# A change to a kernel

A Trainium2 kernel in raw Bass. Each change is traced through the code before it is run; then its result is given, and at the end why.

## The inputs

From the reference program:

~~~python
D_MODEL = 1024
BATCH = 1
SEQ = 512
DEPTH = 2
GRID_W = 64
CTX_LEN = 256
N_MIXERS = 2
NORM_EPS = 1e-6
MLA_HEADS = 8
QK_NOPE = 128
QK_ROPE = 64
V_DIM = 128
Q_LORA = 256
KV_LORA = 128
MLA_WIDTH = MLA_HEADS * V_DIM
MLA_IN_WIDTH = Q_LORA + KV_LORA + QK_ROPE + MLA_WIDTH
ROPE_AXIS_DIM = QK_ROPE // 2
ROPE_THETA = 10000.0
Q_BLOCK = 128
FOURIER_WIDTH = D_MODEL
FOURIER_GROUPS = 8
FOURIER_GROUP_DIM = FOURIER_WIDTH // FOURIER_GROUPS
N_MLA_LAYERS = (DEPTH + 1) // 2
N_FOURIER_LAYERS = DEPTH // 2
ADA_STD = 0.5 * D_MODEL ** -0.5
DEPTH_2 = 1
MOBA_HEADS = 8
MOBA_HEAD_DIM = 64
MOBA_BLOCK = 256
MOBA_TOPK = 3
MOBA_Q_CHUNK = 32
GLA_HEADS = 4
GLA_DK = D_MODEL // 2 // GLA_HEADS
GLA_DV = D_MODEL // GLA_HEADS
GLA_GATE_RANK = 16
GLA_GATE_TAU = 16.0
GLA_CHUNK = 64
T5_BUCKETS = 32
T5_MAX_DIST = 128
D_FF = 4 * D_MODEL
EPS = 1e-6
MOBA_WIDTH = MOBA_HEADS * MOBA_HEAD_DIM
GLA_K_WIDTH = GLA_HEADS * GLA_DK
GLA_V_WIDTH = GLA_HEADS * GLA_DV
D_IN = sum(IN_SPLIT_SIZES)
def setup_inputs(seed=0):
    out = dict(first_inputs(seed))
    for name, value in second_inputs(seed + 1).items():
        if name != "x":
            out[name + "_2"] = value
    return out
def setup_inputs(seed=0):
    import zlib
    import numpy as np
    out = dict(_drawn_inputs(seed))
    spreads = {}
    factors = {'ctx': 7.263,
     'norm_g': 8.0,
     'b_ada': 3.451,
     'mla_g_qa': 8.0,
     'mla_g_kva': 8.0,
     'moba_q_norm_g_2': 8.0,
     'moba_k_norm_g_2': 8.0,
     'gla_gate_bias_2': 4.037,
     'gla_out_norm_g_2': 3.493,
     't5_bias_2': 3.232}
    for name, (base, spread) in spreads.items():
        noise = np.random.default_rng([zlib.crc32(name.encode()), seed]).standard_normal(out[name].shape)
        drawn = base * np.exp(spread * noise) if base else spread * noise
        out[name] = jnp.asarray(drawn.astype(out[name].dtype))
    for name, factor in factors.items():
        out[name] = (out[name] * factor).astype(out[name].dtype)
    return out
~~~

## The kernel

This version passes the check below. Parts that the changes do not touch are left out, as marked.

~~~python
import math
from contextlib import ExitStack
import numpy as np
import concourse.bass as bass
from concourse import mybir
P = 128
T = 512
TC = 256
TK = T + TC
D = 1024
KC = D // P
TT = T // P
# ... lines 13 to 16 left out
ROPE = 64
# ... lines 18 to 22 left out
HALF = T // 2
MH = 8
MD = 64
# ... lines 26 to 35 left out
A0, G1, HD, MO, FG, FZ, FO, MV, MK, MS, BM, GK, GG, BG, WO, FF = (
# ... lines 37 to 64 left out
    norm = 1.0 / math.sqrt(T * GROUP)
# ... lines 66 to 92 left out
def build(nc, d):
# ... lines 94 to 98 left out
    with ctx:
# ... lines 100 to 105 left out
        HT = at("residual", 0, [P, KC, T])
        UH = at("u_hi", 16, [P, KC, T], f32r)
        UL = at("u_lo", 32, [P, KC, T], f32r)
        RAW = at("w_raw", 48, [P, 2, KC * P])
        WH = at("w_hi", 56, [P, 4, KC * P], f32r)
        WL = at("w_lo", 72, [P, 4, KC * P], f32r)
        YH = at("y_hi", 88, [P, KC, T], f32r)
        YL = at("y_lo", 104, [P, KC, T], f32r)
        SG = at("gated", 120, [P, KC, T])
# ... lines 115 to 119 left out
        ONES = at("ones", 153, [P, P])
        COLS = at("cols", 153.5, [P, P])
        ADAL = [at(f"ada_lat{n}", 154 + 0.125 * n, [P, 24]) for n in range(2)]
        ADAC = at("ada_ctx", 154.25, [P, 16])
        MULL = [at(f"mul_lat{n}", 154.375 + 0.0625 * n, [P, KC]) for n in range(2)]
# ... lines 125 to 128 left out
        NMAX = at("neg_max", 154.75, [P, 4])
        PSUM_ = at("prob_sum", 154.8125, [P, 4])
        EPST = at("eps", 154.875, [P, 1])
# ... lines 132 to 134 left out
        RS = at("rstd", 156, [P, T])
        ACC = at("sq_sum", 158, [P, T])
        SQ = at("squares", 160, [P, 2, T])
        E = at("stage", 164, [P, 2, T])
        UCH = at("uc_hi", 88, [P, KC, TC], f32r)
        UCL = at("uc_lo", 96, [P, KC, TC], f32r)
# ... lines 141 to 143 left out
        XTOK = at("x_tok", 104, [P, TT, D])
# ... lines 145 to 148 left out
        JUNK = at("junk", 170, [P, D])
        CTOK = at("ctx_tok", 174, [P, TC // P, D])
# ... lines 151 to 173 left out
        DFH, DFL = at("dft_tok_hi", 168, [P, 8, HALF], f32r), at("dft_tok_lo", 176, [P, 8, HALF], f32r)
# ... lines 175 to 179 left out
        DFR = at("dft_tok_raw", 136, [P, 8, HALF])
# ... lines 181 to 206 left out
        AMH, AML = at("attn_hi", 201, [P, T], f32r), at("attn_lo", 203, [P, T], f32r)
        AMF = at("attn", 205, [P, T])
        EB, EN = at("exp_decay", 156, [P, T]), at("exp_growth", 158, [P, T])
        GVH, GVL = at("gv_hi", 88, [P, TT, T], f32r), at("gv_lo", 104, [P, TT, T], f32r)
        QDH = [at("qdec_hi0", 112, [P, T], f32r), at("qdec_hi1", 168, [P, T], f32r)]
        QDL = [at("qdec_lo0", 114, [P, T], f32r), at("qdec_lo1", 172, [P, T], f32r)]
        DEC = at("chunk_decay", 154.6875, [P, 2, NCH])
        GSIG = at("gate_gla_sb", 168, [P, KC, T])
        KIH, KIL = at("kinv_hi", 116, [P, T], f32r), at("kinv_lo", 118, [P, T], f32r)
# ... lines 216 to 221 stand in the diff
            return ap.bitcast(f32)
        raw_full = [sem(f"raw_full{s}") for s in range(2)]
        hi_done = sem("w_hi_done")
        lo_done = sem("w_lo_done")
        tile_done = sem("tile_done")
        s_vec = sem("vec_loaded")
        s_x = sem("x_loaded")
        s_ctx = sem("ctx_loaded")
        s_const = sem("const_loaded")
        mo_half = sem("attention_out_first_half")
# ... lines 232 to 261 left out
        norm = {k: sem(f"norm_{k}") for k in ("h", "sq", "acc", "ss", "sqrt", "rstd", "e", "hi", "lo")}
        HALVES = (slice(0, HALF), slice(HALF, T))
        N0 = 4 + 2 * 4
        def so_far(n, k):
            if n == 0:
                return 0
            first = {"acc": N0 + 2, "h": N0, "sq": N0, "ss": 2, "sqrt": 2, "rstd": 2}.get(k, 2 * KC)
            return first + {"acc": KC + 2, "ss": 1, "sqrt": 1, "rstd": 1}.get(k, KC) * (n - 1)
# ... lines 270 to 474 left out
        def _(pool):
            def split_lo(t0, i, j, per=4):
                pool.wait_ge(hi_done, tile_no(t0 + 1, i, j, per))
                pool.tensor_tensor(WL[:, j, :], RAW[:, j % 2, :], f(WH[:, j, :]), ALU.subtract).then_inc(lo_done, 1)
            def clear_sum(n):
                pool.memset(ACC[:, 0:T // 2], 0.0).then_inc(norm["acc"], 1)
                pool.memset(ACC[:, T // 2:T], 0.0).then_inc(norm["acc"], 1)
                pool.wait_ge(norm["acc"], so_far(n, "acc") + 2)
            def add_square(n, c, slot):
                pool.wait_ge(norm["sq"], so_far(n, "sq") + c + 1)
                pool.wait_ge(norm["acc"], so_far(n, "acc") + c + 2)
                pool.tensor_tensor(ACC[:], ACC[:], SQ[:, slot, :], ALU.add).then_inc(norm["acc"], 1)
# ... lines 487 to 493 left out
            def head_lo(h):
                pool.wait_ge(hi_done, HD + h + 1)
                pool.tensor_tensor(WL[:, h % 4, 0:768], RAW[:, h % 2, 0:768], f(WH[:, h % 4, 0:768]), ALU.subtract).then_inc(lo_done, 1)
# ... lines 497 to 501 left out
            def add_half_square(n, cols):
                pool.wait_ge(norm["sq"], n + 1)
                pool.wait_ge(norm["acc"], n + 2)
                pool.tensor_tensor(ACC[:, cols], ACC[:, cols], SQ[:, n % 2, cols], ALU.add).then_inc(norm["acc"], 1)
# ... lines 506 to 521 left out
            pool.wait_ge(norm["rstd"], 2)
# ... lines 523 to 525 left out
            with pool.Fori(0, 2) as i:
                for j in range(4):
# ... lines 528 to 530 left out
                    pool.tensor_tensor(ACC2[:], ACC2[:], E[:, j % 2, :], ALU.add).then_inc(s2_acc, 1)
# ... lines 532 to 568 left out
        def _(act):
            def split_hi(t0, i, j, per=4):
                act.wait_ge(raw_full[j % 2], raw_count(t0, i, j, per))
                act.activation(WH[:, j, :], RAW[:, j % 2, :], ACT.Copy).then_inc(hi_done, 1)
            act.wait_ge(cols_done, 1)
            for n in range(2):
                act.activation(CACT[:, :, n], COLS[:, 8 * n:8 * n + 8], ACT.Silu).then_inc(cact_done, 1)
# ... lines 576 to 582 left out
            act.activation(RSC[:, 0:TT], RSC[:, 0:TT], ACT.Sqrt, scale=1.0 / D, bias=EPST[:]).then_inc(row_ss, 1)
            for c in range(KC):
                act.wait_ge(x_t, c + 1)
                act.activation(HT[:, c, :], bank(c % 4), ACT.Copy).then_inc(x_copied, 1)
# ... lines 587 to 597 left out
            act.activation(RSC[:, TT:6], RSC[:, TT:6], ACT.Sqrt, scale=1.0 / D, bias=EPST[:]).then_inc(row_ss, 1)
# ... lines 599 to 604 left out
            for c in range(KC):
                act.activation(UH[:, c, :], XN[:, c, :], ACT.Identity, scale=MULL[0][:, c:c + 1], bias=ADAL[0][:, c:c + 1]).then_inc(u0_hi, 1)
            for c in range(KC):
                act.wait_ge(u0_e, KC + c + 1)
                act.activation(UCH[:, c, :], E[:, c % 2, 0:TC], ACT.Copy).then_inc(u0_hi, 1)
# ... lines 610 to 624 left out
            act.activation(RQ[:], bank(6), ACT.Sqrt, scale=1.0 / QL, bias=EPST[:]).then_inc(a_sqrt, 1)
            act.wait_ge(a_ss, 4)
            act.activation(RKV[:, 0:TC], bank(4, TC, TC), ACT.Sqrt, scale=1.0 / KVL, bias=EPST[:])
            act.activation(RKV[:, TC:TK], bank(7), ACT.Sqrt, scale=1.0 / KVL, bias=EPST[:]).then_inc(a_sqrt, 1)
            def head_hi(h):
                act.wait_ge(kv_raw[h % 2], 16 * (h // 2 + 2) if h % 2 else 32 * (h // 2 + 1))
                act.wait_ge(raw_full[h % 2], raw_count(HD, None, h))
                act.activation(WH[:, h % 4, 0:768], RAW[:, h % 2, 0:768], ACT.Copy).then_inc(hi_done, 1)
# ... lines 633 to 668 left out
            def exps(j, q):
                n = 4 * j + q
                act.wait_ge(s_max, n + 1)
                act.activation(PA[:, q % 2, :], PB[:, (4 + 2 * (q % 2)) * T:(4 + 2 * (q % 2)) * T + TK], ACT.Exp, scale=MLA_SCALE,
                               bias=NMAX[:, q % 2:q % 2 + 1], accum_out=PSUM_[:, q % 2:q % 2 + 1]).then_inc(s_exp, 1)
            def turned(j, q):
                n = 4 * j + q
                act.wait_ge(t_mm, n + 1)
                act.activation(PTH[:, :, q * P:(q + 1) * P], PB[:, 2 * T:2 * T + TK].rearrange("p (k n) -> p k n", n=P),
# ... lines 678 to 681 left out
            def output(j):
                act.wait_ge(o_e, j + 1)
                act.activation(UH[:, j, :], E[:, 1, :], ACT.Copy).then_inc(o_hi, 1)
# ... lines 685 to 689 left out
            for j in range(HEADS):
# ... lines 691 to 716 left out
                    head_hi(j + 3)
                elif j >= 5:
                    split_hi(MO, None, j - 5)
            unit(LAST, O_LAT)
            output(LAST)
            split_hi(MO, None, 3)
            act.activation(DUMMY[:, 0:1], EPST[:], ACT.Sqrt)
            def half_square(n, c, cols):
                act.wait_ge(norm["h"], n + 1)
                act.wait_ge(norm["acc"], n + 1)
# ... lines 727 to 737 stand in the diff
            for j in range(4):
                half_square(j, j, slice(0, T))
                split_hi(MO + 4, None, j)
# ... lines 741 to 751 stand in the diff
            act.wait_ge(s_dft, 80)
            act.activation(CDH[:], CDR[:], ACT.Copy).then_inc(df_hi, 1)
# ... lines 754 to 761 stand in the diff
                act.activation(SG[:, 4 + j, :], bank(j), ACT.Silu)
                split_hi(FZ, None, j)
            with act.Fori(0, 2) as i:
                def z_in(j):
                    act.wait_ge(tile_done, tile_no(FZ + 1, i, j))
                    if j >= 2:
                        act.wait_ge(z_fold, 4 * i + (j - 1))
                    act.activation(ZR[:, j % 2, :], bank(j), ACT.Copy).then_inc(z_raw, 1)
                    split_hi(FZ + 4, i, j)
                    act.wait_ge(z_fold, 4 * i + (j + 1))
                    act.activation(ZH[:, j % 2, :], ZF[:, j % 2, :], ACT.Copy).then_inc(z_hi, 1)
                def a_in(j):
                    act.wait_ge(d_mm, 4 * i + (j + 1))
                    act.activation(AH[:, j % 2, :], PB[:, 4 * T:6 * T], ACT.Copy).then_inc(d_hi, 1)
                def y_in(j):
                    act.wait_ge(f_e, 4 * i + (j + 1))
                    act.activation(YH[:, 4 * i + j, :], E[:, j % 2, :], ACT.Copy).then_inc(f_hi, 1)
# ... lines 779 to 791 left out
            with act.Fori(0, 2) as i:
                for j in range(4):
# ... lines 794 to 800 left out
                    act.activation(E[:, j % 2, :], HT[:, c, :], ACT.Square, scale=COLS[:, bass.ds(4 * i + (fg + j), 1)])
                    act.activation(SQ[:, j % 2, :], HT[:, c, :], ACT.Square).then_inc(norm["sq"], 1)
                    act.activation(XH[:, c, :], HT[:, c, :], ACT.Copy, scale=MULC[:, bass.ds(4 * i + j, 1)]).then_inc(norm["hi"], 1)
                    split_hi(FO + 4, i, j)
            act.wait_ge(s2_mix, 1)
            act.activation(RT[:], WM[:], ACT.Sqrt, scale=1.0 / D, bias=DUMMY[:, 1:2]).then_inc(r1_sqrt, 1)
            def key_tile_hi(j):
                act.wait_ge(tile_done, MV + j + 1)
                split_hi(MK, None, j)
            def unit_hi(c):
                act.wait_ge(u0_e, 2 * KC + c + 1)
                act.activation(UH[:, c, :], E[:, c % 2, :], ACT.Copy).then_inc(u0_hi, 1)
            def next_tile_hi(n):
                act.wait_ge(tile_done, MS + n - 3)
                split_hi(MS + n - n % 4, None, n % 4)
# ... lines 816 to 818 left out
            act.activation(RS[:], RS[:], ACT.Sqrt, scale=1.0 / D, bias=DUMMY[:, 1:2]).then_inc(norm["sqrt"], 1)
            act.activation(RS1[:], bank(1), ACT.Sqrt, scale=1.0 / D, bias=EPST[:]).then_inc(r1_sqrt, 1)
# ... lines 821 to 827 left out
            for m in range(TT):
                act.activation(VH[:, m, :], bank(4 + m), ACT.Copy, scale=RT[:, m:m + 1]).then_inc(v_hi, 1)
            for n in range(3):
                next_tile_hi(n)
            def key_root(m):
                act.wait_ge(k_sum, m + 1)
                act.activation(KS[:, m, :], KS[:, m, :], ACT.Sqrt, scale=1.0 / MD, bias=EW[:, m:m + 1]).then_inc(q_rt, 1)
# ... lines 835 to 844 left out
            def query_hi(p):
                act.activation(QH[p][:], bank(q_bank(p)), ACT.Copy, scale=QGAIN[:]).then_inc(q_hi, 1)
            def query_roots(p):
                act.wait_ge(q_ss, p // 2 + 1)
                act.activation(QR[:, p:p + 2, :, :], bank(q_sum_bank(p), 16).rearrange("p (a k n) -> p a k n", a=2, n=2), ACT.Sqrt,
                               scale=1.0 / MD, bias=EPST[:]).then_inc(q_rt, 1)
# ... lines 851 to 857 left out
            for p in range(4):
                act.wait_ge(k_t, p + 1)
                act.activation(KH[:, p, :], bank(p), ACT.Copy, scale=COLS[:, K_GAIN]).then_inc(q_hi, 1)
# ... lines 861 to 912 left out
            for h in range(GH):
                act.wait_ge(l_min, h + 1)
                act.activation(BT[:, h, :], bank(h), ACT.Abs, bias=COLS[:, gb + h:gb + h + 1]).then_inc(l_abs, 1)
            act.wait_ge(l_abs, GH)
            act.activation(BT[:], BT[:], ACT.Exp, scale=-1.0).then_inc(l_abs, 1)
            act.wait_ge(l_abs, GH + 1)
            act.activation(BT[:], BT[:], ACT.Ln, bias=1.0).then_inc(l_ln, 1)
            with act.Fori(0, 2) as i:
# ... lines 921 to 924 left out
                def decays(hh):
                    n = 2 * i + hh
                    act.activation(EB[:], BT[:, n, :], ACT.Exp, scale=1.0 / TAU).then_inc(g_ex, 1)
                    act.activation(EN[:], BT[:, n, :], ACT.Exp, scale=-1.0 / TAU).then_inc(g_ex, 1)
                    act.activation(DEC[:, hh, :].unsqueeze(2), BT[:, n, :].rearrange("p (n c) -> p n c", c=CH)[:, :, CH - 1:CH],
                                   ACT.Exp, scale=1.0 / TAU).then_inc(g_ex, 1)
                def operands(hh):
                    n = 2 * i + hh
                    act.wait_ge(g_e, 4 * i + (2 * hh + 1))
                    act.activation(QDH[hh][:], E[:, 0, :], ACT.Copy).then_inc(g_hi, 1)
# ... lines 935 to 937 left out
                    act.activation(KIH[:], E[:, 1, :], ACT.Copy).then_inc(g_hi, 1)
                    act.wait_ge(kd_d, n + 1)
                    act.activation(SQ[:, 0, :], SQ[:, 0, :], ACT.Exp, scale=1.0 / TAU).then_inc(kd_x, 1)
# ... lines 941 to 953 left out
                def out_gate(j, b):
                    act.wait_ge(tile_done, tile_no(GK + 9, i, j, 12))
                    act.activation(SG[:, 4 * i + j, :], bank(b), ACT.Copy).then_inc(y_s, 1)
                    split_hi(GK + 12, i, j, 12)
                def root_silu(hh):
# ... lines 959 to 962 left out
                    act.activation(E[:, 0, :], bank(4 if hh else 1), ACT.Sqrt, scale=1.0 / DV, bias=EPST[:]).then_inc(go_rt, 1)
                    act.activation(SG[:, bass.ds(4 * i + 2 * hh, 2), :], SG[:, bass.ds(4 * i + 2 * hh, 2), :], ACT.Silu).then_inc(g_si, 1)
# ... lines 965 to 990 left out
            for c in range(KC):
                act.wait_ge(y_e, c + 1)
                act.activation(YH[:, c, :], SG[:, c, :], ACT.Copy).then_inc(y_hi, 1)
# ... lines 994 to 998 left out
            with act.Fori(0, 2) as i:
                for j in range(4):
# ... lines 1001 to 1004 left out
                    act.activation(UH[:, c, :], E[:, j % 2, :], ACT.Copy).then_inc(x_hi, 1)
            with act.Fori(0, 2) as i:
                for j in range(4):
# ... lines 1008 to 1010 left out
                    act.activation(SQ[:, j % 2, :], HT[:, c, :], ACT.Square).then_inc(norm["sq"], 1)
                    act.activation(YH[:, c, :], HT[:, c, :], ACT.Copy, scale=COLS[:, bass.ds(4 * i + (ROW["norm2"] + j), 1)])\
                        .then_inc(norm["hi"], 1)
                    split_hi(WO + 4, i, j)
            root(2, 4)
            def quarter(i):
                t0 = FF + 48 * (i is None)
                at8 = lambda k: 24 + k if i is None else 8 * i + k
                for b in range(8):
# ... lines 1020 to 1023 left out
                    act.activation(E[:, b % 2, :], bank(j), ACT.Relu).then_inc(f_r, 1)
                    split_hi(t0 + (b // 4) * 4 + 4, i, j, 16)
                    act.wait_ge(f_r, at8(b + 1))
                    act.activation(UH[:, b, :], E[:, b % 2, :], ACT.Square).then_inc(f_sq, 1)
# ... lines 1028 to 1039 left out
        def _(v):
# ... lines 1041 to 1045 left out
            v.memset(ONES[:], 1.0).then_inc(ones_set, 1)
            v.memset(EPST[:], EPS).then_inc(ones_set, 1)
# ... lines 1048 to 1061 left out
            for c in range(KC):
                v.tensor_tensor(XN[:, c, :], HT[:, c, :], bank(3), ALU.mult).then_inc(xn_done, 1)
# ... lines 1064 to 1068 left out
            v.tensor_tensor(BROW[:], PB[:, 4 * T:4 * T + TOEP], MROW[:], ALU.add).then_inc(bias_row, 1)
# ... lines 1070 to 1079 left out
            for n in range(2 * KC + 1):
# ... lines 1081 to 1089 left out
                if n >= 1:
                    m = n - 1
                    c, lat = m % KC, m < KC
                    hi, lo = (UH, UL) if lat else (UCH, UCL)
                    v.wait_ge(u0_e, n)
                    v.wait_ge(u0_hi, n)
                    v.tensor_tensor(lo[:, c, :], E[:, m % 2, 0:T if lat else TC], f(hi[:, c, :]), ALU.subtract).then_inc(u0_lo, 1)
# ... lines 1097 to 1117 left out
            rotate(KP[:, TC:TK], bank(3), E[:, 0, :]).then_inc(a_n, 1)
# ... lines 1119 to 1129 left out
            for n, (lo, hi, src) in enumerate(((KPL, KPH, KP), (CQL, CQH, CQ), (CKL, CKH, CK))):
                v.wait_ge(a_hi, n + 1)
                v.tensor_tensor(lo[:], src[:], f(hi[:]), ALU.subtract).then_inc(a_lo, 1)
# ... lines 1133 to 1137 left out
            def unit(j, u):
# ... lines 1139 to 1144 left out
                elif u == ROPED:
                    hi, lo = slice(ROPE * par, ROPE * (par + 1)), slice(ROPE * (1 - par), ROPE * (2 - par))
                    v.tensor_tensor(QPS[lo, par, :], QPF[hi, :], f(QPS[hi, par, :]), ALU.subtract).then_inc(un_lo, 1)
# ... lines 1148 to 1153 left out
            def scale(j, q):
                n, par = 4 * j + q, q % 2
                v.wait_ge(s_exp, n + 1)
                link(v.reciprocal(PSUM_[:, 2 + par:3 + par], PSUM_[:, par:par + 1]))
                v.tensor_scalar(PA[:, par, :], PA[:, par, :], PSUM_[:, 2 + par:3 + par], None, ALU.mult).then_inc(s_scaled, 1)
            def turned(j, q):
                n = 4 * j + q
                v.wait_ge(t_hi, n + 1)
                v.tensor_tensor(PTL[:, :, q * P:(q + 1) * P], PB[:, 2 * T:2 * T + TK].rearrange("p (k n) -> p k n", n=P),
                                f(PTH[:, :, q * P:(q + 1) * P]), ALU.subtract).then_inc(t_lo, 1)
            def top(j, q):
                n, par = 4 * j + q, q % 2
                v.wait_ge(s_mm, n + 1)
                link(v.reduce_max(NMAX[:, 2 + par:3 + par], PB[:, (4 + 2 * par) * T:(4 + 2 * par) * T + TK], AX))
# ... lines 1168 to 1174 left out
            def output(j):
                v.wait_ge(tile_done, HD + j + 1)
                v.tensor_tensor(E[:, 1, :], out_bank(j), SG[:, j, :], ALU.mult).then_inc(o_e, 1)
            def output_lo(j):
                v.wait_ge(o_hi, j + 1)
                v.tensor_tensor(UL[:, j, :], E[:, 1, :], f(UH[:, j, :]), ALU.subtract).then_inc(o_lo, 1)
# ... lines 1181 to 1185 left out
            scale(0, 0)
            unit(0, TURNED)
            scale(0, 1)
            for j in range(HEADS):
# ... lines 1190 to 1202 left out
                scale(j, 2)
# ... lines 1204 to 1209 left out
                scale(j, 3)
# ... lines 1211 to 1215 left out
                if nxt:
                    scale(j + 1, 0)
                    top(j + 1, 1)
                turned(j, 3)
                if nxt:
                    scale(j + 1, 1)
            unit(LAST, O_LAT)
            output(LAST)
            output_lo(LAST)
            def rstd(n):
                v.wait_ge(norm["sqrt"], so_far(n, "sqrt") + 1)
                v.reciprocal(RS[:], RS[:]).then_inc(norm["rstd"], 1)
                v.wait_ge(norm["rstd"], so_far(n, "rstd") + 1)
            def attention_added(c, out, cols):
# ... lines 1230 to 1247 stand in the diff
                attention_added(c, bank(c, HALF), HALVES[1])
            for c in range(4):
                v.wait_ge(tile_done, MO + c + 1)
                attention_added(c, bank(c), slice(0, T))
            for c in range(4, KC):
                v.wait_ge(mo_half, c - 3)
# ... lines 1254 to 1273 stand in the diff
            v.wait_ge(df_hi, 1)
            v.tensor_tensor(CDL[:], CDR[:], f(CDH[:]), ALU.subtract).then_inc(df_lo, 1)
            v.wait_ge(df_hi, 2)
            v.tensor_tensor(DFL[:], DFR[:], f(DFH[:]), ALU.subtract).then_inc(df_lo, 1)
            v.wait_ge(ada_mm, 12)
            link(v.tensor_tensor(ADAL[1][:, 16:24], mod[:, 24:32, 0], COLS[:, b0 + 40:b0 + 48], ALU.add))
            with v.Fori(0, 2) as i:
                def z_in(j):
                    v.wait_ge(z_raw, 4 * i + (j + 1))
                    if j >= 2:
                        v.wait_ge(z_lo, 4 * i + (j - 1))
                    v.tensor_tensor(ZF[:, j % 2, 0:HALF], ZR[:, j % 2, 0:HALF], ZR[:, j % 2, HALF:T], ALU.add)
                    v.tensor_tensor(ZF[:, j % 2, HALF:T], ZR[:, j % 2, 0:HALF], ZR[:, j % 2, HALF:T], ALU.subtract).then_inc(z_fold, 1)
                    v.wait_ge(z_hi, 4 * i + (j + 1))
                    v.tensor_tensor(ZL[:, j % 2, :], ZF[:, j % 2, :], f(ZH[:, j % 2, :]), ALU.subtract).then_inc(z_lo, 1)
                def a_in(j):
                    v.wait_ge(d_hi, 4 * i + (j + 1))
                    v.tensor_tensor(AL[:, j % 2, :], PB[:, 4 * T:6 * T], f(AH[:, j % 2, :]), ALU.subtract).then_inc(d_lo, 1)
                def y_in(j):
# ... lines 1293 to 1296 left out
                    v.tensor_tensor(E[:, j % 2, :].rearrange(two, two=2), bank(6 + j % 2).rearrange("p (two t) -> p two t", two=2),
                                    SG[:, 4 * i + j, :].rearrange(two, two=2), ALU.mult).then_inc(f_e, 1)
                    v.wait_ge(f_hi, 4 * i + (j + 1))
                    v.tensor_tensor(YL[:, 4 * i + j, :], E[:, j % 2, :], f(YH[:, 4 * i + j, :]), ALU.subtract).then_inc(f_lo, 1)
# ... lines 1301 to 1315 left out
            with v.Fori(0, 2) as i:
                for j in range(4):
                    c = 4 * i + j
                    v.wait_ge(tile_done, tile_no(FO + 1, i, j))
                    v.scalar_tensor_tensor(HT[:, c, :], bank(j), ADAL[1][:, bass.ds(4 * i + (16 + j), 1)], HT[:, c, :], ALU.mult, ALU.add)\
                        .then_inc(norm["h"], 1)
                    v.wait_ge(norm["hi"], so_far(1, "hi") + c + 1)
                    v.scalar_tensor_tensor(XL[:, c, :], HT[:, c, :], MULC[:, bass.ds(4 * i + j, 1)], f(XH[:, c, :]), ALU.mult, ALU.subtract)\
                        .then_inc(norm["lo"], 1)
# ... lines 1325 to 1327 left out
            v.tensor_scalar(EW[:], WM[:], EPS / D, EPS ** 3, ALU.mult, ALU.add).then_inc(s2_mix, 1)
            v.wait_ge(r1_sqrt, 1)
            v.reciprocal(RT[:], RT[:]).then_inc(w_rstd, 1)
            v.wait_ge(norm["ss"], so_far(1, "ss") + 1)
            v.wait_ge(s2_ss, 2)
            link(v.tensor_copy(RS[:], bank(1)))
            v.scalar_tensor_tensor(RS[:], RS[:], EPS, bank(2), ALU.mult, ALU.add).then_inc(s2_mix, 1)
            rstd(1)
            for c in range(KC + 1):
                if c < KC:
                    if c >= 2:
                        v.wait_ge(u0_lo, 2 * KC + c - 1)
                    v.scalar_tensor_tensor(E[:, c % 2, :], HT[:, c, :], MULC[:, c:c + 1], RS[:], ALU.mult, ALU.mult).then_inc(u0_e, 1)
                if c >= 1:
                    m = c - 1
                    v.wait_ge(u0_hi, 2 * KC + c)
                    v.tensor_tensor(UL[:, m, :], E[:, m % 2, :], f(UH[:, m, :]), ALU.subtract).then_inc(u0_lo, 1)
# ... lines 1345 to 1348 left out
            link(v.reciprocal(RS1[:], RS1[:]))
            def final_gain(c0, c1):
                for c in range(c0, c1):
                    v.scalar_tensor_tensor(HT[:, c, :], HT[:, c, :], COLS[:, fg + c:fg + c + 1], RS1[:], ALU.mult, ALU.mult)
# ... lines 1353 to 1392 left out
            def scale(m, q):
# ... lines 1394 to 1449 left out
            with v.Fori(0, 2) as i:
                steps.loop(i, 2 * 7)
                def operands(hh):
                    n = 2 * i + hh
                    v.wait_ge(g_ex, 6 * i + (3 * hh + 1))
                    v.scalar_tensor_tensor(E[:, 0, :], GQK[:, hh, :], DK ** -0.5, EB[:], ALU.mult, ALU.mult).then_inc(g_e, 1)
                    v.wait_ge(g_ex, 6 * i + (3 * hh + 2))
                    v.tensor_tensor(E[:, 1, :], GQK[:, 2 + hh, :], EN[:], ALU.mult).then_inc(g_e, 1)
# ... lines 1458 to 1461 left out
                    v.tensor_tensor(QDL[hh][:], E[:, 0, :], f(QDH[hh][:]), ALU.subtract).then_inc(g_lo, 1)
                    v.wait_ge(g_hi, 4 * i + (2 * hh + 2))
                    v.tensor_tensor(KIL[:], E[:, 1, :], f(KIH[:]), ALU.subtract).then_inc(g_lo, 1)
# ... lines 1465 to 1488 left out
                def normed(hh):
# ... lines 1490 to 1494 left out
                    for x in range(2):
                        v.scalar_tensor_tensor(tmp[x], bank(2 + x), COLS[:, og + x:og + x + 1], E[:, 0, :], ALU.mult, ALU.mult).then_inc(on_done, 1)
                    v.wait_ge(on_done, 4 * i + (2 * hh + 3))
                    v.wait_ge(g_si, n + 1)
                    for x in range(2):
                        c = 4 * i + 2 * hh + x
                        v.tensor_tensor(SG[:, c, :], SG[:, c, :], tmp[x], ALU.mult).then_inc(y_e, 1)
# ... lines 1502 to 1519 left out
            for c in range(KC):
                v.wait_ge(y_hi, c + 1)
                v.tensor_tensor(YL[:, c, :], SG[:, c, :], f(YH[:, c, :]), ALU.subtract).then_inc(y_lo, 1)
            with v.Fori(0, 2) as i:
                steps.loop(i, 4)
                for j in range(4):
# ... lines 1526 to 1529 left out
                    v.tensor_tensor(E[:, j % 2, :], E[:, j % 2, :], MX[:, c, :], ALU.add).then_inc(x_e, 1)
                    v.wait_ge(x_hi, c + 1)
                    v.tensor_tensor(UL[:, c, :], E[:, j % 2, :], f(UH[:, c, :]), ALU.subtract).then_inc(x_lo, 1)
            steps.leave(2)
            with v.Fori(0, 2) as i:
                for j in range(4):
                    c = 4 * i + j
                    v.wait_ge(tile_done, tile_no(WO + 1, i, j))
                    v.tensor_tensor(HT[:, c, :], bank(j), HT[:, c, :], ALU.add).then_inc(norm["h"], 1)
                    v.wait_ge(norm["hi"], so_far(2, "hi") + c + 1)
                    v.scalar_tensor_tensor(YL[:, c, :], HT[:, c, :], COLS[:, bass.ds(4 * i + (ROW["norm2"] + j), 1)], f(YH[:, c, :]),
                                           ALU.mult, ALU.subtract).then_inc(norm["lo"], 1)
            rstd(2)
            link(v.tensor_tensor(RS[:], RS[:], RS[:], ALU.mult))
            def quarter(i):
                t0 = FF + 48 * (i is None)
                at8 = lambda k: 24 + k if i is None else 8 * i + k
                for b in range(8):
# ... lines 1548 to 1550 left out
                    v.tensor_tensor(UL[:, b, :], SQ[:, b % 2, :], f(UH[:, b, :]), ALU.subtract).then_inc(f_ylo, 1)
                for b in range(8):
                    v.wait_ge(tile_done, tile_no(t0 + 8 + (b // 4) * 4 + 1, i, b % 4, 16))
                    link(v.tensor_tensor(FTMP[:, b % 2, :], bank(b % 4), RS[:], ALU.mult))
                    v.tensor_tensor(HT[:, b, :], FTMP[:, b % 2, :], HT[:, b, :], ALU.add).then_inc(f_h, 1)
# ... lines 1556 to 1563 left out
        def _(pe):
            def three(out, ah, al, bh, bl, first, last):
                pe.matmul(out, ah, bh, start=first, stop=False)
                pe.matmul(out, ah, bl, start=False, stop=False)
                return pe.matmul(out, al, bh, start=False, stop=last)
            def wsl(w, j, k):
                return w[:, j, k * P:(k + 1) * P]
            def product(t, j, xh, xl, n=KC, ready=None, before=0):
                pe.wait_ge(lo_done, t + 1)
                for k in range(n):
                    if ready is not None:
                        pe.wait_ge(ready, before + (k + 1))
# ... lines 1576 to 1627 left out
            for j in range(4):
# ... lines 1629 to 1642 left out
                if j == 2:
                    for n in range(2):
                        pe.wait_ge(a_sq, n + 1)
                        pe.matmul(bank(6), ONES[:], SQ[:, n, :], start=n == 0, stop=n == 1).then_inc(a_ss, 1)
            pe.wait_ge(a_sq, 3)
            pe.matmul(bank(4, TC, TC), ONES[:], SQ[:, 1, 0:TC], start=True, stop=True).then_inc(a_ss, 1)
            pe.wait_ge(a_sq, 4)
            pe.matmul(bank(7), ONES[:], SQ[:, 0, :], start=True, stop=True).then_inc(a_ss, 1)
# ... lines 1651 to 1663 left out
            def unit(j, u):
# ... lines 1665 to 1680 left out
                if u == NOPED or u == ROPED:
                    for k in range(2):
                        mm = three(out, wq(WH, k, NOPE * u), wq(WL, k, NOPE * u), CQH[:, k, :], CQL[:, k, :], k == 0, k == 1)
                elif u == K_LAT:
                    mm = three(out, wk(WH), wk(WL), CKH[:, TC:TK], CKL[:, TC:TK], True, True)
                else:
                    mm = three(out, wk(WH), wk(WL), CKH[:, 0:TC], CKL[:, 0:TC], True, True)
                mm.then_inc(un_mm, 1)
            def scores(j, q):
# ... lines 1690 to 1695 left out
                for b, (k0, k1) in enumerate(((0, T), (T, TK))):
                    out = bank(4 + 2 * par + b, k1 - k0)
                    three(out, QNH[:, j % 2, s], QNL[:, j % 2, s], KNH[j % 2][:, k0:k1], KNL[j % 2][:, k0:k1], True, False)
                    pe.matmul(out, QPS[:, j % 2, s], KPH[:, k0:k1], start=False, stop=False)
                    mm = pe.matmul(out, QPS[:, j % 2, s], KPL[:, k0:k1], start=False, stop=True)
# ... lines 1701 to 1708 left out
            def weigh(j, q0=0, q1=4):
# ... lines 1710 to 1713 left out
                for k in range(TK // P):
                    mm = three(unit_out(j, O_LAT)[:, s], CTH[:, k, :], CTL[:, k, :], PTH[:, k, s], PTL[:, k, s], k == 0, k == TK // P - 1)
                if q1 == 4:
                    mm.then_inc(un_mm, 1)
            def output(j):
                pe.wait_ge(un_lo, unit_no(j, O_LAT) if j >= LAST - 1 else unit_no(j + 2, K_LAT))
                s = slice(512 + P, 512 + 2 * P)
                three(out_bank(j), WH[:, j % 4, s], WL[:, j % 4, s], OLH[:], OLL[:], True, True).then_inc(tile_done, 1)
# ... lines 1722 to 1752 left out
            weigh(LAST, 2, 3)
            weigh(LAST, 3, 4)
            for j in range(4):
                pe.wait_ge(lo_done, MO + j + 1)
                for k in range(KC):
                    if j == 0:
                        if k == 4:
                            output(LAST)
                        pe.wait_ge(o_lo, k + 1)
                    mm = three(bank(j), wsl(WH, j, k), wsl(WL, j, k), UH[:, k, :], UL[:, k, :], k == 0, k == KC - 1)
# ... lines 1763 to 1794 stand in the diff
                modulation(r)
            pe.wait_ge(s_mask, 16)
            pe.wait_ge(df_lo, 2)
            with pe.Fori(0, 2) as i:
                def dims(j):
                    pe.wait_ge(z_lo, 4 * i + (j + 1))
                    if j >= 1:
                        pe.wait_ge(d_lo, 4 * i + j)
                    for q in range(4):
                        s = slice(q * P, (q + 1) * P)
                        mm = three(bank(4, 2 * GROUP, 2 * GROUP * q), ZH[:, j % 2, s], ZL[:, j % 2, s], CDH[:], CDL[:], True, True)
                    mm.then_inc(d_mm, 1)
                def toks(j):
# ... lines 1808 to 1810 left out
                    for odd in range(2):
                        for k in range(4):
# ... lines 1813 to 1815 left out
                            mm = three(bank(6 + j % 2, HALF, HALF * odd), AH[:, j % 2, s], AL[:, j % 2, s],
                                       DFH[:, mat, :], DFL[:, mat, :], k == 0, k == 3)
                    mm.then_inc(f_mm, 1)
                def lin(j):
                    product(tile_no(FZ, i, j), j, UH, UL)
# ... lines 1821 to 1832 left out
            linear(FO, YH, YL, ready=f_lo)
            def rows_tile(t, j, b, ready=None):
                pe.wait_ge(lo_done, t + j + 1)
                for k in range(2):
                    if ready is not None:
                        pe.wait_ge(ready, so_far(1, "lo") + 2 * j + k + 1)
                    n = slice(k * T, (k + 1) * T)
                    for m in range(TT):
                        s = slice(m * P, (m + 1) * P)
                        mm = three(bank(b + m), XH[:, 2 * j + k, s], XL[:, 2 * j + k, s], WH[:, j, n], WL[:, j, n],
                                   2 * j + k == 0, 2 * j + k == KC - 1)
                mm.then_inc(tile_done, 1)
            rows_tile(MV, 0, 4, ready=norm["lo"])
            rows_tile(MV, 1, 4, ready=norm["lo"])
            pe.wait_ge(norm["acc"], so_far(1, "acc") + KC + 2)
            pe.wait_ge(s2_acc, KC + 1)
            for a, acc in enumerate((ACC, ACC2)):
                for m in range(TT):
                    mm = pe.matmul(bank(0, 2, 2 * (4 * a + m)), acc[:, m * P:(m + 1) * P], ONES[:, 0:2], start=True, stop=True)
            mm.then_inc(s2_ss, 1)
            sums(1, 1)
            pe.matmul(bank(2), ONES[:], ACC2[:], start=True, stop=True).then_inc(s2_ss, 1)
            rows_tile(MV, 2, 4, ready=norm["lo"])
            rows_tile(MV, 3, 4, ready=norm["lo"])
# ... lines 1857 to 1859 left out
            def tile(n, b, k0=0, k1=KC):
                if k0 == 0:
                    pe.wait_ge(lo_done, MS + n + 1)
                for k in range(k0, k1):
                    mm = three(bank(b), wsl(WH, n % 4, k), wsl(WL, n % 4, k), UH[:, k, :], UL[:, k, :], k == 0, k == KC - 1)
                if k1 == KC:
# ... lines 1866 to 2119 left out
~~~

## The check

Each version is built for the chip and then run in the instruction-level simulator with its race detector on. The run must end, and the outputs must be finite and agree with the reference within bounds. A version can fail by a data race, a semaphore race, a deadlock, NaN or inf, wrong values, a read of memory that it has not written, or a refusal by the build. The simulator fills memory that was never written with NaN and refuses most reads of bytes that still belong to an earlier tile. The race detector takes semaphore waits and drains, with what follows from them, as order. Queue order serves between TensorE's matmuls and transposes, except in the row-tile case below; on another engine it does not order a compute instruction's write after an earlier compute instruction's read, whatever the distance. It also counts as data races, when nothing orders them, two engines on one PSUM bank and 32-partition quadrant, reads included; two matmuls from different row tiles of one tiling mode into one bank and quadrant; and two Pool instructions in which different Q7 cores both read or both write the same 16 partitions, the cores being counted from each operand's start partition. A wait on an engine's compute instruction covers its earlier compute instructions. Most reads of SBUF or PSUM bytes last written under another tensor's name are refused, padding included.

## Change 1, to the kernel above

~~~diff
--- before.py
+++ after.py
@@ -216,6 +216,10 @@
         PB = ctx.enter_context(nc.psum_tensor("psum", [P, 8 * T], f32))
         def bank(b, n=T, o=0):
             return PB[:, b * T + o:b * T + o + n]
+        def norm_stage(h, c):
+            return E[:, c % 2, HALVES[1]] if h else bank(c % 3, HALF)
+        def norm_rstd(h):
+            return RS[:, HALVES[1]] if h else bank(3, HALF)
         def kv_bank(c):
             return bank(4 + 2 * (c % 2) + c // 4, DV, (c // 2) % 2 * DV)
         def f(ap):
@@ -727,11 +731,11 @@
                 act.activation(SQ[:, n % 2, cols], HT[:, c, cols], ACT.Square).then_inc(norm["sq"], 1)
             def half_root(h):
                 act.wait_ge(norm["ss"], h + 1)
-                act.activation(RS[:, HALVES[h]], bank(4 * h, HALF), ACT.Sqrt, scale=1.0 / D, bias=EPST[:]).then_inc(norm["sqrt"], 1)
+                act.activation(RS[:, HALVES[h]], bank(3, HALF), ACT.Sqrt, scale=1.0 / D, bias=EPST[:]).then_inc(norm["sqrt"], 1)
             def half_hi(h, c):
                 n = KC * h + c
                 act.wait_ge(norm["e"], n + 1)
-                act.activation(UH[:, c, HALVES[h]], E[:, n % 2, HALVES[h]], ACT.Identity, bias=ADAL[1][:, c:c + 1]).then_inc(norm["hi"], 1)
+                act.activation(UH[:, c, HALVES[h]], norm_stage(h, c), ACT.Identity, bias=ADAL[1][:, c:c + 1]).then_inc(norm["hi"], 1)
             def root(n, b):
                 act.wait_ge(norm["ss"], so_far(n, "ss") + 1)
                 act.activation(RS[:], bank(b), ACT.Sqrt, scale=1.0 / D, bias=EPST[:]).then_inc(norm["sqrt"], 1)
@@ -741,11 +745,13 @@
             for j in range(4):
                 half_square(4 + j, 4 + j, HALVES[0])
             half_root(0)
-            for j in range(4):
+            half_square(8, 4, HALVES[1])
+            split_hi(FG, None, 0)
+            for j, chunks in ((1, (0, 1, 2)), (2, (3, 4, 5)), (3, (6, 7))):
+                for c in chunks:
+                    half_hi(0, c)
                 half_square(8 + j, 4 + j, HALVES[1])
                 split_hi(FG, None, j)
-                for c in {0: (0,), 1: (1, 2, 3, 4), 2: (5, 6, 7)}.get(j, ()):
-                    half_hi(0, c)
             half_root(1)
             for c in range(KC):
                 half_hi(1, c)
@@ -754,8 +760,8 @@
             act.activation(DFH[:], DFR[:], ACT.Copy).then_inc(df_hi, 1)
             for j in range(4):
                 act.wait_ge(tile_done, FG + j + 1)
-                act.activation(SG[:, j, :].rearrange("p (a n) -> p a n", a=2),
-                               PB[:].rearrange("p (a n) -> p a n", a=2)[:, :, j * T:j * T + HALF], ACT.Silu)
+                act.activation(SG[:, j, HALVES[0]], bank(4 + j, HALF), ACT.Silu)
+                act.activation(SG[:, j, HALVES[1]], bank(j, HALF), ACT.Silu)
                 split_hi(FG + 4, None, j)
             for j in range(4):
                 act.wait_ge(tile_done, FG + 4 + j + 1)
@@ -1230,18 +1236,17 @@
                 v.scalar_tensor_tensor(HT[:, c, cols], out, ADAL[0][:, 16 + c:17 + c], HT[:, c, cols], ALU.mult, ALU.add).then_inc(norm["h"], 1)
             def half_rstd(h):
                 v.wait_ge(norm["sqrt"], h + 1)
-                v.reciprocal(RS[:, HALVES[h]], RS[:, HALVES[h]]).then_inc(norm["rstd"], 1)
+                v.reciprocal(norm_rstd(h), RS[:, HALVES[h]]).then_inc(norm["rstd"], 1)
                 v.wait_ge(norm["rstd"], h + 1)
             def half_e(h, c):
-                n = KC * h + c
-                if n >= 2:
-                    v.wait_ge(norm["lo"], n - 1)
-                v.scalar_tensor_tensor(E[:, n % 2, HALVES[h]], HT[:, c, HALVES[h]], MULL[1][:, c:c + 1], RS[:, HALVES[h]],
+                if c >= 3 - h:
+                    v.wait_ge(norm["lo"], KC * h + c - 2 + h)
+                v.scalar_tensor_tensor(norm_stage(h, c), HT[:, c, HALVES[h]], MULL[1][:, c:c + 1], norm_rstd(h),
                                        ALU.mult, ALU.mult).then_inc(norm["e"], 1)
             def half_lo(h, c):
                 n = KC * h + c
                 v.wait_ge(norm["hi"], n + 1)
-                v.scalar_tensor_tensor(UL[:, c, HALVES[h]], E[:, n % 2, HALVES[h]], ADAL[1][:, c:c + 1], f(UH[:, c, HALVES[h]]),
+                v.scalar_tensor_tensor(UL[:, c, HALVES[h]], norm_stage(h, c), ADAL[1][:, c:c + 1], f(UH[:, c, HALVES[h]]),
                                        ALU.add, ALU.subtract).then_inc(norm["lo"], 1)
             def second_half(c):
                 v.wait_ge(tile_done, MO + c + 1)
@@ -1254,20 +1259,21 @@
                 attention_added(c, bank(c - 4, HALF), HALVES[0])
             second_half(4)
             half_rstd(0)
-            for c in range(KC + 1):
-                if c < KC:
-                    half_e(0, c)
-                if c >= 1:
-                    half_lo(0, c - 1)
-                if c == 1 or c == 5:
-                    second_half(5 if c == 1 else 6)
+            half_e(0, 0)
+            half_e(0, 1)
+            for c in range(KC):
+                if c < KC - 2:
+                    half_e(0, c + 2)
+                half_lo(0, c)
+                if c == 0 or c == 3:
+                    second_half(5 if c == 0 else 6)
             second_half(7)
             half_rstd(1)
-            for c in range(KC + 1):
-                if c < KC:
-                    half_e(1, c)
-                if c >= 1:
-                    half_lo(1, c - 1)
+            half_e(1, 0)
+            for c in range(KC):
+                if c < KC - 1:
+                    half_e(1, c + 1)
+                half_lo(1, c)
             v.wait_ge(norm["lo"], 2 * KC)
             for r in range(6, 8):
                 modulation(r)
@@ -1763,32 +1769,35 @@
                 mm.then_inc(tile_done, 1)
             def half_sums(h):
                 pe.wait_ge(norm["acc"], 2 + 4 + 4 * (h + 1))
-                pe.matmul(bank(4 * h, HALF), ONES[:], ACC[:, HALVES[h]], start=True, stop=True).then_inc(norm["ss"], 1)
-            def half_tile(h, j, k0=0, k1=KC, ready=False):
+                pe.matmul(bank(3, HALF), ONES[:], ACC[:, HALVES[h]], start=True, stop=True).then_inc(norm["ss"], 1)
+            def half_tile(h, j, b, k0=0, k1=KC, ready=False):
                 for k in range(k0, k1):
                     if ready:
                         pe.wait_ge(norm["lo"], KC * h + k + 1)
-                    mm = three(bank(4 * h + j, HALF), wsl(WH, j, k), wsl(WL, j, k), UH[:, k, HALVES[h]], UL[:, k, HALVES[h]],
+                    mm = three(bank(b, HALF), wsl(WH, j, k), wsl(WL, j, k), UH[:, k, HALVES[h]], UL[:, k, HALVES[h]],
                                k == 0, k == KC - 1)
                 return mm
             for j in range(4):
                 pe.wait_ge(lo_done, MO + 4 + j + 1)
-                half_tile(0, j).then_inc(mo_half, 1)
-            half_tile(1, 0, 0, 6)
+                half_tile(0, j, j).then_inc(mo_half, 1)
+            half_tile(1, 0, 4, 0, 6)
             half_sums(0)
-            half_tile(1, 0, 6, KC).then_inc(tile_done, 1)
+            half_tile(1, 0, 4, 6, KC).then_inc(tile_done, 1)
             for j in range(1, 4):
-                half_tile(1, j).then_inc(tile_done, 1)
+                half_tile(1, j, 4 + j).then_inc(tile_done, 1)
             def sums(n, b):
                 pe.wait_ge(norm["acc"], so_far(n, "acc") + KC + 2)
                 pe.matmul(bank(b), ONES[:], ACC[:], start=True, stop=True).then_inc(norm["ss"], 1)
             for j in range(4):
                 pe.wait_ge(lo_done, FG + j + 1)
-                half_tile(0, j, ready=j == 0)
-                if j == 0:
+                if j == 1:
+                    half_tile(0, j, 4 + j, 0, 3)
                     half_sums(1)
-            for j in range(4):
-                half_tile(1, j, ready=j == 0).then_inc(tile_done, 1)
+                    half_tile(0, j, 4 + j, 3, KC)
+                else:
+                    half_tile(0, j, 4 + j, ready=j == 0)
+            for j in range(4):
+                half_tile(1, j, j, ready=j == 0).then_inc(tile_done, 1)
             for j in range(4):
                 product(FG + 4 + j, j, UH, UL)
             for r in range(6, 8):
~~~

### Trace

1. The diff, in order.
- New helpers: `norm_stage(h, c)` is PSUM bank c%3 (256 columns) for half 0 and `E[:, c % 2]` upper columns for half 1. `norm_rstd(h)` is bank 3 for half 0 and RS for half 1.
- ACT: `half_root` reads bank 3, and `half_hi` reads `norm_stage`.
- ACT: squares 8..11, FG splits and `half_hi(0, c)` are reordered.
- ACT: the gate Silu becomes two instructions, banks 4+j and j.
- Vector: `half_rstd`, `half_e` and `half_lo` use the helpers. The slot wait changes. Half 0 issues e two ahead, with `second_half(5)` and `(6)` moved.
- PE: `half_sums` goes to bank 3. `half_tile` takes a bank. FG half 0 uses banks 4..7 and half 1 banks 0..3. `half_sums(1)` moves inside FG tile 1.

2. Operand legality. `half_e(0, c)` takes HT (SBUF) and bank 3 and writes bank c%3 in f32. `half_lo(0, c)` takes bank c%3 and UH. Each has one PSUM tensor input, and the write is 4-byte. The Trainium skill's PSUM page allows one PSUM tensor input per Vector instruction and 4-byte writes by Vector. `reciprocal(bank 3, RS)` and the ACT Identity read from PSUM also fit. Pool adds from SQ into ACC, both SBUF.

3. Can `half_sums(0)` overwrite bank 3 while attention tile 7, half 0 is unread? It waits acc >= 2+4+4 = 10, that is two clears and squares 0..7. Square 7 waits `norm["h"]` >= 8, which is `attention_added(7, bank(3, HALF), ...)` finished. The read is over. The open group at that moment, `half_tile(1, 0, 4, 0, 6)`, is in bank 4, so the start flag in bank 3 does not clear its bits.

4. Bank 3 onward, half 0. ACT reads it after ss >= 1 and writes RS. Vector waits sqrt >= 1, writes bank 3 from RS, and waits rstd >= 1 before reading it. ACT and Vector are never both on bank 3. PE meanwhile writes only banks 4..7.

5. First writes of banks 0..2 by `half_e(0, 0..2)`, which have no slot wait. Their previous users are PE tiles MO+4..6 and Vector reads for chunks 4..6. The chain h >= 8, square 7, acc 10, ss 1, sqrt 1 leads to Vector's own wait in `half_rstd(0)`, so both are behind it.

6. Slot reuse in half 0: `if c >= 3 - h: wait lo >= KC*h + c - 2 + h`.
- c=3: lo >= 1, so `half_lo(0, 0)` has read bank 0, and it had itself waited hi >= 1, so ACT's read is over too.
- c=5: lo >= 3, bank 2 last read by chunk 2.
- c=7: lo >= 5, bank 1 last read by chunk 4.
All exact. Between these, `half_lo(0, c)` waits hi >= c+1 before reading the bank ACT read. While ACT reads chunk c+1, Vector is on bank c%3 or on bank (c+2)%3. These are three distinct banks, plus bank 3.

7. Half 1: c=2 waits lo >= 9, which is `half_lo(1, 0)`; c=7 waits lo >= 14, chunk 5. With two E slots that is exact. `e(1, 0)` and `e(1, 1)` have no wait. E slot 1 was last read by the attention output's hi and lo. PE waited o_lo >= 8 before finishing the first MO tiles, and that precedes everything in half 0. Older slot-0 users lie before that stage.

8. Can the reordered ACT and Vector queues lock? The h count after `second_half(4)` is 9.
- ACT: square 8 (h 9), FG split 0, hi 0,1,2. These need e >= 3; Vector issues e0, e1, e2 without waits.
- Vector: lo(0,0), then `second_half(5)` gives h 10, so square 9 proceeds.
- ACT hi 3,4,5: e3, e4, e5 need lo >= 1, 2, 3, which need only hi 1, 2, 3. Then lo(0,3) needs hi 4 and `second_half(6)` gives h 11 for square 10.
- ACT hi 6,7 need e7, which waits lo >= 5. `lo(0, 7)` follows with hi 8, then `second_half(7)` gives h 12 for square 11.
ACT then enters `half_root(1)`. Squares and splits keep their mutual order, so the Pool additions and splits meet the same sequence.

9. WH slot j is rewritten by `split_hi(FG, None, j)`. Square 8+j still stands before it, waiting h >= 9+j. That needs `tile_done` of MO+4+j, so PE has finished with WH[j] and WL[j].

10. PE in FG half 0. Tile 0 in bank 4 waits lo >= 1; `second_half(4)` came before that on Vector. By its end lo >= 8. Tile 1 uses bank 5; `second_half(5)` stands before lo 2, so its read is done. After three k, `half_sums(1)` waits acc >= 14 = 2 clears + 12 squares. Those squares need h 12, so `second_half(6)` and `(7)` are over before tiles 2 and 3 write banks 6 and 7. `half_sums(1)` writes bank 3, whose last reader `half_e(0, 7)` precedes lo 8. The open group is in bank 5 and keeps its bits.

11. Could PE hang in the middle of tile 1? It waits lo_done FG+2, fed by split 1 after hi 0..2 and square 9, and acc 14, fed by ACT and Pool work. None of that work waits for a later PE result, since tiles MO+4..7 were issued earlier. It proceeds.

12. FG half 1 in banks 0..3 starts with lo >= 9..16. lo 9 implies sqrt >= 2, so ACT's read of bank 3 in `half_root(1)` is over. Banks 0..2 had their last reads before lo 8. UH and UL: the half-0 columns are rewritten only after ss 1, issued after all half-0 MO tiles. The half-1 columns are rewritten after ss 2, issued after all MO tiles. PE completes matmuls in program order by the Trainium skill's TensorE page, so those semaphores cover the reads.

13. Gates: `tile_done` FG+j+1 comes with half 1 in bank j, and half 0 in bank 4+j finished earlier. The Silu pair maps bank 4+j to the lower columns and bank j to the upper ones, matching the swapped placement. The next writer of bank j, `product(FG + 4 + j, j)`, waits lo_done, which follows the split issued behind both Silus. The later `dims` writes to banks 4 and 5 sit behind those same waits.

14. The body of `modulation` and the place of `mod` are in lines left out. PE calls it after lo_done FG+8, when every gate read is done, so the swap opens nothing visible there.

15. The riskiest new access is Vector's write of bank c%3 beside ACT's reads. It closes with `v.wait_ge(norm["lo"], KC * h + c - 2 + h)` together with the hi wait in `half_lo`. Arithmetic is the same as before, and no fault stands on the printed lines. The forecast is a pass.

Verdict before the run: it passes the check (chance of passing: 90 in 100).

### Result

The version passed the check. It also gave the right result on a Trainium2 chip.

## Why change 1 passed

A near version failed with a data race:

~~~text
PsumBankConflict: PSUM bank conflict (core 0): PE WRITE(psum) and the earlier Activation READ(psum) both use PSUM bank 0, partitions 0-31, and nothing orders them: the earlier instruction is Activation instruction #223 and engine PE is only synchronized with Activation instructions through #218.
Prior Instruction I-2009 : ACT Activation wait:S[norm_e]>=4 out=[dt.float32r@u_hi_50_set+1536:[[4096, 128], [1, 256]]] in=[dt.float32@psum_set:[[4096, 128], [1, 256]], dt.float32@ada_lat1_69_set+3:[[24, 128], [1, 1]], 1, 0] func=ActivationFunctionType.Identity  update:S[norm_hi]++1
[cut]
~~~

From that version to this one (the hunks that bear on the fault; 4 others are left out):

~~~diff
--- before.py
+++ after.py
@@ -218,7 +218,7 @@
             return PB[:, b * T + o:b * T + o + n]
         def norm_stage(h, c):
-            return bank(4 * h + c % 3, HALF)
+            return E[:, c % 2, HALVES[1]] if h else bank(c % 3, HALF)
         def norm_rstd(h):
-            return bank(4 * h + 3, HALF)
+            return RS[:, HALVES[1]] if h else bank(3, HALF)
         def kv_bank(c):
             return bank(4 + 2 * (c % 2) + c // 4, DV, (c // 2) % 2 * DV)
@@ -1771,20 +1770,20 @@
             def half_sums(h):
                 pe.wait_ge(norm["acc"], 2 + 4 + 4 * (h + 1))
-                pe.matmul(bank(4 * h, HALF), ONES[:], ACC[:, HALVES[h]], start=True, stop=True).then_inc(norm["ss"], 1)
-            def half_tile(h, j, k0=0, k1=KC, ready=False):
+                pe.matmul(bank(3, HALF), ONES[:], ACC[:, HALVES[h]], start=True, stop=True).then_inc(norm["ss"], 1)
+            def half_tile(h, j, b, k0=0, k1=KC, ready=False):
                 for k in range(k0, k1):
                     if ready:
                         pe.wait_ge(norm["lo"], KC * h + k + 1)
-                    mm = three(bank(4 * h + j, HALF), wsl(WH, j, k), wsl(WL, j, k), UH[:, k, HALVES[h]], UL[:, k, HALVES[h]],
+                    mm = three(bank(b, HALF), wsl(WH, j, k), wsl(WL, j, k), UH[:, k, HALVES[h]], UL[:, k, HALVES[h]],
                                k == 0, k == KC - 1)
                 return mm
             for j in range(4):
                 pe.wait_ge(lo_done, MO + 4 + j + 1)
-                half_tile(0, j).then_inc(mo_half, 1)
-            half_tile(1, 0, 0, 6)
+                half_tile(0, j, j).then_inc(mo_half, 1)
+            half_tile(1, 0, 4, 0, 6)
             half_sums(0)
-            half_tile(1, 0, 6, KC).then_inc(tile_done, 1)
+            half_tile(1, 0, 4, 6, KC).then_inc(tile_done, 1)
             for j in range(1, 4):
-                half_tile(1, j).then_inc(tile_done, 1)
+                half_tile(1, j, 4 + j).then_inc(tile_done, 1)
             def sums(n, b):
                 pe.wait_ge(norm["acc"], so_far(n, "acc") + KC + 2)
@@ -1793,11 +1792,11 @@
                 pe.wait_ge(lo_done, FG + j + 1)
                 if j == 1:
-                    half_tile(0, j, 0, 3)
+                    half_tile(0, j, 4 + j, 0, 3)
                     half_sums(1)
-                    half_tile(0, j, 3, KC)
+                    half_tile(0, j, 4 + j, 3, KC)
                 else:
-                    half_tile(0, j, ready=j == 0)
-            for j in range(4):
-                half_tile(1, j, ready=j == 0).then_inc(tile_done, 1)
+                    half_tile(0, j, 4 + j, ready=j == 0)
+            for j in range(4):
+                half_tile(1, j, j, ready=j == 0).then_inc(tile_done, 1)
             for j in range(4):
                 product(FG + 4 + j, j, UH, UL)
~~~

The easiest place to break is PSUM banks 0 to 2, which `norm_stage(0, c)` uses for the staged chunks while PE is already computing the first FG half tile. That tile starts after `norm["lo"]` >= 1, because `ready=j == 0` waits one chunk at a time.

In the near version the tile wrote `bank(4 * h + j, HALF)`, which is bank 0 for h = 0, j = 0. The message's ACT read waits `norm_e` >= 4 and writes `u_hi` at +1536, so it is `half_hi(0, 3)` reading bank 3 % 3 = 0. PE was ordered only through #218. Counting back over split, square and `half_hi` 2 and 1, #218 is likely `half_hi(0, 0)`, the read that lo >= 1 covers. The PE writer is likely that tile's first matmul.

Here `half_tile(0, j, 4 + j, ready=j == 0)` puts the half in banks 4 to 7. Banks 0 to 3 are taken by `half_tile(1, j, j, ready=j == 0)`, whose first wait is lo >= 9, after every half-0 stage read. Half 1 stages in `E[:, c % 2, HALVES[1]]`, so it does not meet the open tiles either.

The deciding rule, from the message and the Trainium skill's PSUM page, is that two engines on one bank and quadrant need an order.

The trace in hindsight. The forecast was right. Steps 10 and 12 decided it together: FG half 0 goes to banks 4 to 7 after the attention reads of those banks, and half 1 enters banks 0 to 3 only from lo >= 9. Step 6 closed the rotation between Vector and ACT. One clause is false: step 14 says that at lo_done FG+8 every gate read is done, but that wait covers only the four Silu pairs of FG to FG+3. The Silus of `bank(j)` for FG+4 to FG+7 wait for `tile_done` of those products, and the one for FG+7 comes after that wait. The change leaves those reads as they were, so the forecast does not suffer. Step 15 named Vector's write beside ACT's reads as the riskiest access, while the near version broke on PE's write beside ACT's read. Step 14 rested on left-out lines (`modulation`); the pass settles that doubt for this version, and also the count in step 8 that the queues do not lock.

To carry over. When a staging buffer moves into PSUM, list every matmul that may start before the last staged chunk is read, and check that its output bank differs from all staging banks, or that it is ordered against the staging accesses to the same bank and quadrant. A per-chunk wait orders it only after the chunks already counted.
